# Feed-forward and HGRN/mLSTM token-mixer layer over 512 tokens

A Trainium2 kernel in Tile, and a series of changes to it. Each change is traced through the code, then its result is given.

The kernel keeps 512 tokens of width 1024 in SBUF as four row blocks, streams weights through raw rings, splits each into a high and a low part, and multiplies by three float32r products per tile. The mixer runs two heads types side by side: HGRN scores are built level by level in `hgrn_level` and merged into `self.sT` by `put`, while the mLSTM path forms scores in `self.pT` and per-chunk states in `self.C`. TensorE writes every product to `ps` tiles, eight one-bank PSUM slots of one tag, and ScalarE and VectorE read them out to SBUF. Generators split many stages into steps, and `fill` interleaves queued weight-product jobs between them. Tile derives semaphores and slot reuse from the tile accesses, and `until` steps the jobs until a named result exists.

## The inputs

The reference program's inputs, by name, type and shape:

~~~text
x: float32 [1, 512, 1024]
norm_pre: float32 [1, 3, 1024]
norm_post: float32 [1, 3, 1024]
ffn1_w_in: float32 [1, 1024, 5632]
ffn1_w_out: float32 [1, 2816, 1024]
w_mix_in: float32 [1, 1024, 3592]
conv_w: float32 [1, 4, 512]
conv_b: float32 [1, 512]
mlstm_gate_bias: float32 [1, 8]
hgrn_lb_logits: float32 [2, 512]
hgrn_norm: float32 [1, 512]
mlstm_norm: float32 [1, 512]
w_mix_out: float32 [1, 1024, 1024]
ffn2_w_in: float32 [1, 1024, 5632]
ffn2_w_out: float32 [1, 2816, 1024]
~~~

## The kernel

This version passes the check below. Parts that the changes do not touch are left out, as marked.

~~~python
from collections import deque
from contextlib import ExitStack, contextmanager
import concourse.bass as bass
import concourse.tile as tile
from concourse import mybir
from concourse.masks import make_identity
F32 = mybir.dt.float32
F32R = mybir.dt.float32r
AF = mybir.ActivationFunctionType
ALU = mybir.AluOpType
PSUM = bass.MemoryType.PSUM
P = 128
T = 512
D = 1024
FF = 2816
NT = T // P
ND = D // P
NF = FF // P
EPS = 1e-6
RAW, WBUF, PAD, LATE, NEAR = 3, 4, 128, 112, 48
PAIRS = NF // 2
HALF = T // 2
KH = ND // 2
FILL = (6, 5, 2, 2)
NH = 4
W = 512
HQ, HF, HI, HG, MQ, MV, MO, MG = 0, 512, 1024, 1536, 2048, 2560, 3072, 3584
LEVELS = (1, 64, 32, 16, 8, 4, 2)
TINY = 1e-37
I32 = mybir.dt.int32
HEAD = 3
HEADS = [("c1", 0), ("c3", 0), ("c2", 0), ("c4", 0), ("p1", 1), ("e1", 0), ("e3", 0)]
HEADS += [("e2", 0), ("p1", 2), ("p2", 1), ("e4", 0), ("p2", 2)]
ORDER = HEADS + [(p, 1) for p in ("p7", "p5", "p3", "p6")] + [("p5", 2), ("p7", 2), ("p3", 2), ("p4", 1), ("p6", 2)]
for _t in range(HEAD, PAIRS):
    if _t == HEAD:
        ORDER += [("p1", _t), ("p3", _t), ("p5", _t), ("p4", _t - 1)] + [(p, _t) for p in ("p7", "p6", "p2")]
    else:
        ORDER += [("p1", _t), ("p4", _t - 1)] + [(p, _t) for p in ("p3", "p5", "p7", "p6", "p2")]
class Load:
    def __init__(self, key, src, a, b, ring="raw", depth=3, ahead=3, group=None):
        self.key, self.src, self.a, self.b, self.ring, self.depth, self.ahead = key, src, a, b, ring, depth, ahead
        self.group = group
class Item:
    def __init__(self, key, loads, rows=None, adds=(), dst=None):
        self.key, self.loads, self.rows, self.adds, self.dst = key, loads, rows, adds, dst
        self.reads = {key, *(k for pair in adds for k in pair)}
class Layer:
    def __init__(self, ctx, tc, aps):
# ... lines 50 to 52 left out
        pool = lambda name, **kw: ctx.enter_context(tc.tile_pool(name=name, bufs=1, **kw))
# ... lines 54 to 56 left out
        self.ident = self.cp.tile([P, P], F32, name="ident")
        make_identity(nc, self.ident)
        self.nhalf = self.cp.tile([P, 8], F32, name="nhalf")
        nc.gpsimd.memset(self.nhalf, -0.5)
        self.xs = self.cp.tile([P, NT, D], F32, name="xs")
        self.xq = [self.cp.tile([P, 2, KH, HALF], F32R, name=f"xq{n}") for n in range(4)]
        self.prm = self.cp.tile([P, 36], F32, name="prm")
    def nm(self, s):
        self.uid += 1
        return f"{s}_{self.uid}"
    def ps(self):
        return self.psp.tile([P, 512], F32, tag="ps", bufs=8, name=self.nm("ps"))
    def col(self, n=1):
        return self.sp.tile([P, n], F32, tag=f"col{n}", bufs={1: 12}.get(n, 4), name=self.nm("col"))
    def gain(self, tag, row):
        g = self.cp.tile([P, D], F32, tag=tag, bufs=1, name=self.nm(tag))
        self.nc.sync.dma_start(g, row.broadcast_to([P, D]))
        return g
    def gain_pe(self, tag, row):
        nc = self.nc
        g = self.cp.tile([P, D], F32, tag=tag, bufs=1, name=self.nm(tag))
# ... lines 78 to 83 left out
        for h in range(2):
            ps = self.ps()
            v = slice(512 * h, 512 * h + 512)
            nc.tensor.matmul(ps, one, r[:, v], start=True, stop=True)
            nc.vector.tensor_copy(g[:, v], ps)
        return g
    def spin(self, n):
        for _ in range(n):
            self.nc.tensor.matmul(self.spare[:, :P], self.ident, self.ident, start=True, stop=True)
    def mm3(self, ps, sh, sl, mh, ml, start, stop, **kw):
        mm = self.nc.tensor.matmul
        mm(ps, sh, mh, start=start, stop=False, **kw)
        mm(ps, sh, ml, start=False, stop=False, **kw)
        mm(ps, sl, mh, start=False, stop=stop, **kw)
    def xop(self, k, part, t0, t1):
        q = self.xq[2 * (t0 // HALF) + k // KH]
        return q[:, part, k % KH, t0 % HALF : (t1 - 1) % HALF + 1]
    def weights(self, items):
# ... lines 102 to 113 left out
        for ld in order:
# ... lines 115 to 119 left out
            if ld.group is not None:
                latest[ld.group] = max(latest.get(ld.group, -1), at)
        for ld in order:
            self.due.setdefault(ats[ld] if ld.group is None else latest[ld.group], []).append(ld)
        self.first = {key: n[0] for key, n in users.items()}
        self.raw = {}
    def load_due(self, n):
        lds = self.due.pop(n, ())
        for ld in lds:
            pool = self.wp if ld.ring == "raw" else self.hpool
            self.raw[ld.key] = pool.tile([P, ld.a, ld.b], F32, tag=ld.ring, bufs=ld.depth, name=self.nm(ld.ring))
        for ld in sorted(lds, key=lambda ld: self.first[ld.key]):
            self.load(ld)
    def start_loads(self):
        lds = self.due[-1]
        self.due[-1] = []
        load, self.load = self.load, lambda ld: None
        self.due[-1] = lds
        self.load_due(-1)
        self.load = load
        return deque(sorted(lds, key=lambda ld: self.first[ld.key]))
    def load(self, ld):
        self.nc.sync.dma_start(self.raw[ld.key], ld.src)
    def split(self):
# ... lines 144 to 149 left out
        else:
            if self.wt is None:
                self.wt = self.wp.tile([P, 2 * D * WBUF + PAD], F32R, name="w")
            taken = {(n, late) for n, late, _ in self.slot.values()}
            fit = [(n, late) for late in (True, False) for n in self.free if (n - 1 if late else n + 1, not late) not in taken]
            n, late = next(f for f in fit if not f[1] or (it.key[0] == "mix" and b == 512))
            self.free.remove(n)
            o = PAD + 2 * D * n - 16 * late
# ... lines 158 to 166 left out
        else:
            for j in range(a):
                nc.scalar.activation(hi[:, j], raw[:, j], AF.Copy, scale=rows[:, j : j + 1])
            yield
            for j in range(a):
# ... lines 172 to 174 left out
        with self.behind(*self.hold):
            for out, other in it.adds:
                o, c = self.raw[out], self.raw[other]
                nc.gpsimd.tensor_tensor(o, o, c, op=ALU.add)
        self.load_due(self.done)
        self.done += 1
        yield
    def both(self, w):
        return w if isinstance(w, tuple) else (w[:, 0], w[:, 1])
    def place(self, t, a, late=False):
        o = LATE if late else 0
        return t[:, o : o + 2 * D].rearrange("p (b k t) -> p b k t", b=2, k=a)
    def feed(self, most=WBUF):
        while self.items and self.alive + sum(not own for _, own in self.ready) < most:
            for _ in self.split():
                pass
    def pull(self, feed=True):
        if feed:
            self.feed()
        w, own = self.ready.popleft()
        self.alive += not own
        return w
    def drop(self, w):
        self.alive -= 1
        self.free.append(self.slot.pop(id(w))[0])
    def rpow(self, ss, a, b):
        nc = self.nc
        n = ss.shape[1]
        m, r = self.col(n), self.col(n)
        nc.gpsimd.tensor_scalar(m, ss, a, b, op0=ALU.mult, op1=ALU.add)
        nc.gpsimd.tensor_tensor(r, m, self.nhalf[:, :n], op=ALU.pow)
        return r
    def turn(self, src, h):
        pt = self.ps()
        for c in range(4):
            k = 4 * h + c
            self.nc.tensor.transpose(pt[:, c * P : (c + 1) * P], src[:, k * P : (k + 1) * P], self.ident)
        return pt.rearrange("p (c t) -> p c t", c=4)
    def two(self, dst, i, src):
        v = slice((i % 2) * P, (i % 2 + 1) * P)
        self.nc.scalar.copy(dst[:, 0, :, v], src)
        self.nc.vector.tensor_tensor(dst[:, 1, :, v], src, dst[:, 0, :, v].bitcast(F32), op=ALU.subtract)
    def to_t(self, i, src, halves=(0, 1)):
        for h in halves:
            self.two(self.xq[2 * (i // 2) + h], i, self.turn(src, h))
# ... lines 220 to 263 left out
    def to_s(self, i, src):
        if i < 2:
            for h in range(2):
                g = self.part(i, h, src)
                for _ in range(3):
                    next(g)
                self.copies.append(g)
        else:
            self.gs.append(self.sums(i, src))
            next(self.gs[-1])
    def junk(self):
        return self.sp.tile([P, 512], F32, tag="junk", bufs=1, name=self.nm("junk"))
    def rms(self, halves, scale=1.0):
        nc = self.nc
        s2 = 1.0 / (scale * scale)
# ... lines 279 to 288 left out
    def pre(self, i, g):
# ... lines 290 to 294 left out
        else:
            xn = self.sp.tile([P, D], F32, tag="xn", bufs=1, name=self.nm("xn"))
# ... lines 297 to 300 left out
        return xn
    def post0(self, ps, g, scale):
        y = self.st("y")
        parts = [ps]
        rms = self.rms(parts, scale)
        next(rms)
        self.nc.vector.tensor_tensor(y, ps, g[:, :512], op=ALU.mult)
        return y, parts, rms
    def post1(self, i, y, parts, rms, ps, g):
        nc = self.nc
        parts.append(ps)
        next(rms)
        nc.vector.tensor_tensor(ps, ps, g[:, 512:], op=ALU.mult)
        r = next(rms)
        for h, v in enumerate((y, ps)):
            x = self.xs[:, i, 512 * h : 512 * h + 512]
            added = nc.vector.scalar_tensor_tensor(x, v, r, x, op0=ALU.mult, op1=ALU.add)
        self.added = [self.square, added]
    @contextmanager
    def behind(self, *instructions):
        with ExitStack() as stack:
            for i in instructions:
                stack.enter_context(self.tc.issue_after(i.ins))
            yield
    def last(self, mm, ys, acc, g, after, trans, head):
        for i in range(NT):
            for left in mm(i):
                if i == NT - 1 and left == 2:
                    trans(i - 2)
            self.post1(i, *ys[i], acc[i], g)
            after(i)
            if i == 2:
                trans(0)
        head(trans)
    def in_mm(self, ps, w, t0, t1):
        hs = [(t, t + HALF) for t in range(t0, t1, HALF)]
        for k in range(ND):
            self.in_k(ps, w, k, hs)
    def in_k(self, ps, w, k, hs):
        mm = self.nc.tensor.matmul
        for n, (a, b) in enumerate(((0, 0), (0, 1), (1, 0))):
            for m, (u0, u1) in enumerate(hs):
                mm(
                    ps[:, u0:u1], w[:, a, k, :], self.xop(k, b, u0, u1),
                    start=k + n + m == 0, stop=k == ND - 1 and n == 2, skip_group_check=True,
                )
    def head_mm(self, w):
        ps = self.ps()
        for m, (a, b) in enumerate(((0, 0), (1, 0), (0, 1))):
            for k in range(ND):
                self.nc.tensor.matmul(
                    ps[:, :HALF], w[:, a, k, :], self.xop(k, b, 0, HALF), start=m + k == 0, stop=m == 2 and k == ND - 1
                )
        self.head.append((w, ps))
    def head4(self, trans):
        self.head = []
        for n in range(4):
            self.head_mm(self.pull())
            if n in (0, 2):
                trans(2 + n // 2)
    def open_ffn(self, ctx):
        hp = self.hpool = ctx.enter_context(self.tc.tile_pool(name=self.nm("hp"), bufs=1))
        self.hf = hp.tile([P, NF, T], F32, name=self.nm("hf"))
        self.xf = [self.hf[:, j : j + 2, :].rearrange("p a (b t) -> p (a b) t", t=HALF) for j in (NF - 4, NF - 2)]
        sq = [hp.tile([P, 2 * D + PAD], F32R, tag="s", bufs=3, name=self.nm("sq")) for _ in range(3)]
# ... lines 366 to 375 left out
        self.hs, self.bank, self.later, self.u, self.q, self.had = deque(), {}, deque(), {}, {}, set()
    def prod(self, p, t, feed=True):
        w, left = self.held.pop("c" + p[1]) if p[0] == "e" else self.pull(feed), self.left[p]
        if p[0] == "c":
# ... lines 380 to 395 left out
    def half(self, t, n):
        return self.hf[:, 2 * t : 2 * t + 2, HALF * n : HALF * (n + 1)]
    def two_by(self, ps):
        return ps.rearrange("p (a t) -> p a t", a=2)
# ... lines 400 to 429 left out
    def lag(self):
        while self.later:
            self.later.popleft()()
    def holes(self):
        for _ in range(4):
            self.ps()
    def ffn_head(self, trans):
# ... lines 437 to 448 left out
        S = lambda: [next(g) for g in self.gs]
# ... lines 450 to 481 left out
        def prod():
            p, t = head.popleft()
            self.prod(p, t, False)
            return lambda: self.after(p, t)
# ... lines 486 to 531 left out
    def full_split(self):
        for _ in self.split():
            pass
    def ffn_in(self):
        for p, t in ORDER[len(HEADS) :]:
            self.feed()
            self.lag()
            self.prod(p, t)
            self.after(p, t)
            if t == PAIRS - 1 and p in ("p7", "p6"):
                self.hs.append(self.h_tile(len(self.hs)))
        self.feed()
        self.lag()
    def h_tile(self, k2, dst=None):
        t = dst
        if t is None:
            t = self.place(self.hpool.tile([P, 2 * D + PAD], F32R, tag="s", bufs=3, name=self.nm("hs")), 2)
        src = self.hf[:, 2 * k2 : 2 * k2 + 2, :]
        self.nc.scalar.copy(t[:, 0], src)
        self.nc.vector.tensor_tensor(t[:, 1], src, t[:, 0].bitcast(F32), op=ALU.subtract)
        return t
    def ffn_out(self, gpost_row, scale, after, trans, head):
        NK2, LAST = PAIRS, 4
        seq = [k2 for _ in range(2) for k2 in range(NK2)]
        hs = self.hs
        made = [len(hs)]
        def more(n):
            while made[0] < min(n, len(seq)):
                k2 = seq[made[0]]
                last = made[0] == len(seq) - 1
                dst = self.xq[3].rearrange("p b k t -> p b (k t)").rearrange("p b (k t) -> p b k t", k=2) if last else None
                hs.append(self.h_tile(k2, dst))
                made[0] += 1
        def out_mm(ps, w, h, k2, i):
            for kk in range(2):
                k = 2 * k2 + kk
                s = slice(i * P, (i + 1) * P)
                self.mm3(ps, h[:, 0, kk, s], h[:, 1, kk, s], w[:, 0, kk, :], w[:, 1, kk, :], k == 0, k == NF - 1)
# ... lines 570 to 594 left out
        def mm(i):
            for m, (k2, w) in enumerate(ws):
                out_mm(acc[i], w, hs[m], k2, i)
                if i == NT - 1:
                    self.drop(w)
                yield LAST - 1 - m
        self.last(mm, ys, acc, g, after, trans, head)
    def fill(self, n):
        for _ in range(n):
            while self.jobs:
                try:
                    next(self.jobs[0])
                    break
                except StopIteration:
                    self.jobs.popleft()
    def until(self, name):
        while name not in self.got:
            self.fill(1)
# ... lines 613 to 622 left out
    def t_mm(self, ps, w, k, kk, i):
        s = (i * P, (i + 1) * P)
        self.mm3(ps, self.xop(k, 0, *s), self.xop(k, 1, *s), w[:, 0, kk, :], w[:, 1, kk, :], k == 0, k == ND - 1)
# ... lines 626 to 644 left out
        def item(src, a, b, rows=None):
            key = ("mix", len(made))
            made.append(Item(key, [Load(key, src, a, b)], rows))
        def f(c0):
            for n in range(4):
                item(w[:, c0 + n * P : c0 + (n + 1) * P].rearrange("(k p) f -> p k f", p=P), ND, P)
        pair = lambda m, k2, c0: m[k2 * 2 * P : (k2 + 1) * 2 * P, c0 : c0 + 512].rearrange("(k p) d -> p k d", p=P)
        def t(c0):
            for k2 in range(4):
                item(pair(w, k2, c0), 2, 512)
# ... lines 655 to 659 left out
    def ffn_items(self, name, w_in, w_out):
# ... lines 661 to 673 left out
        def load(t, r, group=None):
            ring = ("raw", 3) if t % 2 == 0 and r != "c" else ("raw2", 5)
            k, c = int(r in "cd"), int(r in "bd")
            c0 = c * FF + t * 2 * P
            src = w_in[k * 4 * P : (k + 1) * 4 * P, c0 : c0 + 2 * P].rearrange("(k p) f -> p k f", p=P)
            return Load((name, t, r), src, KH, 2 * P, *ring, 8, group)
# ... lines 680 to 682 left out
        for p, t in ORDER:
            if p[0] == "e":
                continue
            dst = (lambda n=stay[p]: self.stay[n]) if p in stay else None
            made.append(Item((name, t, place[p]), own.get((p, t), ()), None, adds.get((p, t), ()), dst))
        for h in range(2):
            for k2 in range(PAIRS):
# ... lines 690 to 695 left out
    def small_params(self):
        nc = self.nc
        mc = self.cp
        rows = self.sp.tile([36, P], F32, tag="junk", bufs=1, name="rows")
# ... lines 700 to 704 left out
        pt = self.ps()
        nc.tensor.transpose(pt[:, :36], rows, self.ident[:36, :36])
        nc.vector.tensor_copy(self.prm, pt[:, :36])
        l0, l1 = self.prm[:, 20:24], self.prm[:, 24:28]
        mx, e0, e1 = self.col(4), self.col(4), self.col(4)
        nc.vector.tensor_tensor(mx, l0, l1, op=ALU.max)
# ... lines 711 to 713 left out
        nc.scalar.activation(e1, e1, AF.Exp)
        nc.vector.tensor_tensor(e1, e0, e1, op=ALU.add)
        nc.vector.reciprocal(e1, e1)
        self.lb = mc.tile([P, 4], F32, name="lb")
        nc.vector.tensor_tensor(self.lb, e0, e1, op=ALU.mult)
        self.oml = mc.tile([P, 4], F32, name="oml")
        nc.vector.tensor_scalar(self.oml, self.lb, -1.0, 1.0, op0=ALU.mult, op1=ALU.add)
        self.gb = mc.tile([36, 1], F32, name="gb")
        nc.gpsimd.memset(self.gb, 0.0)
        bias = self.mlstm_gate_bias[0].rearrange("(g h) -> g h", g=2)
        for g in range(2):
            nc.sync.dma_start(self.gb[32 * g : 32 * g + 4, :], bias[g].rearrange("(h o) -> h o", o=1))
        self.tiny = mc.tile([P, 1], F32, name="tiny")
        nc.gpsimd.memset(self.tiny, TINY)
        self.one = mc.tile([P, 1], F32, name="one")
        nc.gpsimd.memset(self.one, 1.0)
    def masks(self, mc, mb):
        nc = self.nc
        self.ones = mb.tile([P, P], F32R, name="ones")
        nc.gpsimd.tensor_copy(self.ones, self.one.broadcast_to([P, P]))
        self.mask = mb.tile([P, len(LEVELS), 64], I32, name="mask")
        nc.gpsimd.memset(self.mask, 1)
# ... lines 736 to 741 left out
        self.eye = mb.tile([P, P], I32, name="eye")
# ... lines 743 to 746 left out
        sel = mb.tile([4, 6, 2, 64], F32, tag="tmp", bufs=1, name="sel")
        nc.gpsimd.memset(sel, 1.0)
        self.sel = mc.tile([36, 6, P], F32R, name="selr")
# ... lines 750 to 758 left out
    def forget_gates(self, mb):
# ... lines 760 to 762 left out
        for p in range(2):
            f = (self.sp, mb)[p].tile([P, 2, T], F32, tag=("xn", "tmp")[p], bufs=1, name=self.nm("f"))
# ... lines 765 to 772 left out
        for p, f in enumerate(fs):
            for a in range(2):
                h = 2 * p + a
                nc.vector.tensor_scalar(
                    f[:, a], f[:, a], self.oml[:, h : h + 1], self.lb[:, h : h + 1], op0=ALU.mult, op1=ALU.add
                )
            kk = mb.tile([P, 2, T], F32, tag="kk", bufs=2, name=self.nm("kk"))
            nc.vector.tensor_scalar(kk, f, -1.0, 1.0, op0=ALU.mult, op1=ALU.add)
            nc.scalar.activation(f, f, AF.Ln)
            self.kk.append(kk)
            self.fill(4)
        for p, f in enumerate(fs):
            G = mb.tile([P, 2, T], F32, tag="G", bufs=2, name=self.nm("G"))
            for a in range(2):
                for c in range(NT):
                    s = slice(c * P, (c + 1) * P)
                    nc.vector.tensor_tensor_scan(G[:, a, s], self.one.broadcast_to([P, P]), f[:, a, s], 0.0, op0=ALU.mult, op1=ALU.add)
            self.G.append(G)
            self.fill(4)
    def st(self, name, n=512, dt=F32):
        return self.sp.tile([P, n], dt, tag="st", bufs=4, name=self.nm(name))
    def hgrn_decays(self, p):
        nc = self.nc
        G, H = self.G[p], self.kk[p]
        nc.scalar.activation(H, H, AF.Ln, bias=self.tiny)
        nc.vector.tensor_tensor(H, G, H, op=ALU.subtract)
        chunks = lambda t: t.rearrange("p a (c t) -> p (a c) t", c=NT)
# ... lines 800 to 806 left out
        d = self.sp.tile([P, 2, T], F32, tag="xn", bufs=1, name=self.nm("ek"))
        nc.vector.tensor_tensor(chunks(d), end.broadcast_to([P, 8, P]), chunks(H), op=ALU.subtract)
        nc.scalar.activation(d, d, AF.Exp)
        return d
    def hgrn_edges(self, p, d):
        nc = self.nc
        qd = self.qd[:, 2 * p : 2 * p + 2, :]
        nc.vector.tensor_tensor(qd, self.q[p][:, :, P:], qd, op=ALU.mult)
        for a in range(2):
            pt = self.ps()
            for c in range(NT - 1):
                nc.tensor.transpose(pt[:, c * P : (c + 1) * P], d[:, a, c * P : (c + 1) * P], self.ident)
            nc.scalar.copy(self.kdt[:, 2 * p + a, :], pt[:, : 3 * P])
    def hgrn_lowest(self, p):
# ... lines 821 to 825 left out
        hi, lo = (by_a(self.cp.tile([P, D], F32R, tag=tag, bufs=1, name=self.nm(tag))) for tag in ("gpre", "gpost"))
        one = self.sp.tile([P, 2, T], F32, tag="xn", bufs=1, name=self.nm("one"))
# ... lines 828 to 838 left out
        for ops in ((hi[:, 0], lo[:, 0]), (hi[:, 1], lo[:, 1]), (nhi, nlo)):
            sc = self.ps()
            for n, m in enumerate(ops):
                nc.tensor.matmul(sc, self.ones, m, start=n == 0, stop=n == 1)
            scs.append(sc)
        yield
        for a in range(2):
            h = 2 * p + a
            nc.vector.copy_predicated(
                self.sT[:, 4 * h : 4 * h + 4, :], self.eye[:, None, :].broadcast_to([P, NT, P]),
                scs[a].rearrange("p (n s) -> p n s", s=P),
            )
        self.put(p, 0, scs[2])
        yield
    def put(self, p, n, sc):
        c = LEVELS[n]
        so = self.sT[:, 8 * p : 8 * p + 8, :].rearrange("p n (b two c) -> p n b two c", two=2, c=c)[:, :, :, 1, :]
        if c >= 32:
            sc3 = sc.rearrange("p (n b c) -> p n b c", n=8, c=c)
            for b in range(64 // c):
                r = slice(2 * c * b, 2 * c * b + c)
                self.nc.scalar.copy(so[r, :, b], sc3[r, :, b])
            return
        mk = self.mask[:, n : n + 1, :].broadcast_to([P, 8, 64]).rearrange("p n (b c) -> p n b c", c=c)
        self.nc.vector.copy_predicated(so, mk, sc.rearrange("p (n b c) -> p n b c", n=8, c=c))
    def hgrn_level(self, p, n, ke):
        nc = self.nc
        c = LEVELS[n]
        q, kk, G = self.q[p], self.kk[p], self.G[p]
        flat = lambda t: t.rearrange("p a t -> p (a t)")
        blk = lambda t: flat(t).rearrange("p (b two c) -> p b two c", two=2, c=c)
        qe = self.st("qe")
        qe3 = qe.rearrange("p (b c) -> p b c", c=c)
        el = self.st("el")
        el3 = el.rearrange("p (b c) -> p b c", c=c)
        ref = blk(G)[:, :, 0, c - 1 : c].broadcast_to([P, 512 // c, c])
        nc.vector.tensor_tensor(qe3, blk(G)[:, :, 1, :], ref, op=ALU.subtract)
        nc.vector.tensor_tensor(el3, ref, blk(kk)[:, :, 0, :], op=ALU.subtract)
        nc.scalar.activation(qe, qe, AF.Exp)
        nc.scalar.activation(blk(ke)[:, :, 0, :], el3, AF.Exp)
        yield
        nc.vector.tensor_tensor(qe3, qe3, blk(q)[:, :, 1, :], op=ALU.mult)
        yield
        sc = self.ps()
        k8, q8 = flat(ke).rearrange("p (n s) -> p n s", s=P), qe.rearrange("p (n u) -> p n u", u=64)
        for m in range(8):
            for b in range(1 if c < 32 else 64 // c):
                r = slice(2 * c * b, 2 * c * b + c) if c >= 32 else slice(0, P)
                u = slice(c * b, c * b + c) if c >= 32 else slice(0, 64)
                nc.tensor.matmul(
                    sc[r, 64 * m + u.start : 64 * m + u.stop], k8[:, m, r], q8[:, m, u], start=True, stop=True,
                    skip_group_check=True,
                )
        yield
        self.put(p, n, sc)
        yield
    def hgrn_levels(self, p, kes, per, then=lambda: None):
        L = [self.hgrn_lowest(p)] + [self.hgrn_level(p, n, kes[n % 2]) for n in range(1, len(LEVELS))]
        N = len(L)
        next(L[0])
        next(L[0])
        self.fill(per // 2)
        next(L[0])
        d = self.hgrn_decays(p)
        self.fill(per // 2)
        next(L[1])
        next(L[0])
# ... lines 906 to 918 left out
    def hgrn_states(self):
        nc = self.nc
        for c in range(NT - 1):
            ps = self.ps()
            for h in range(NH):
                nc.tensor.matmul(
                    ps[:, h * P : (h + 1) * P], self.kdt[:, h, c * P : (c + 1) * P], self.vh[:, c, h, :], start=True, stop=True
                )
            if c == 0:
                nc.vector.tensor_copy(self.S[:, :, 0, :], ps.rearrange("p (h v) -> p h v", h=NH))
            else:
                for h in range(NH):
                    nc.vector.scalar_tensor_tensor(
                        self.S[:, h, c, :], self.S[:, h, c - 1, :], self.eend[:, 4 * h + c : 4 * h + c + 1],
                        ps[:, h * P : (h + 1) * P], op0=ALU.mult, op1=ALU.add,
                    )
            self.fill(2)
    def gate_weights(self, mc, mb):
        nc = self.nc
        raw = mb.tile([P, ND, 8], F32, name="graw")
        nc.sync.dma_start(raw, self.w_mix_in[0][:, MG : MG + 8].rearrange("(k p) f -> p k f", p=P))
        self.gw = mb.tile([P, ND, 100], F32R, name="gw")
# ... lines 941 to 946 left out
    def job_rows(self):
        ps = self.ps()[:100]
        for k in range(ND):
            for n in range(2):
                for m in range(2):
                    v = slice(HALF * m, HALF * (m + 1))
                    self.nc.tensor.matmul(
                        ps[:, v], self.gw[:, k, :], self.xop(k, n, HALF * m, HALF * (m + 1)),
                        start=k + n + m == 0, stop=k == ND - 1 and n == 1, skip_group_check=True,
                    )
            if k % 2 == 1 and k < ND - 1:
                yield
        self.z = self.mb.tile([36, 2, T], F32, tag="tmp", bufs=1, name="z")
        self.nc.scalar.copy(self.z[:, 1], ps[64:100])
        self.nc.vector.scalar_tensor_tensor(self.z[:, 0], ps[0:36], self.gb, self.z[:, 1], op0=ALU.add, op1=ALU.add)
        self.got.add("rows")
        yield
    def gate_rows(self, mc):
# ... lines 965 to 967 left out
        t = self.sp.tile([P, T], F32, tag="junk", bufs=1, name="rowt")
        M, B = t[0:4], t[32:36]
        nc.vector.scalar_tensor_tensor(lf, x, -1.0, x, op0=ALU.mult, op1=ALU.min)
        nc.scalar.activation(lf, lf, AF.Exp)
        nc.scalar.activation(lf, lf, AF.Ln, bias=1.0)
        self.fill(3)
        nc.vector.scalar_tensor_tensor(lf, x, 0.0, lf, op0=ALU.min, op1=ALU.subtract)
        nc.vector.tensor_tensor_scan(B, self.one[32:36].broadcast_to([4, T]), lf, 0.0, op0=ALU.mult, op1=ALU.add)
        nc.vector.tensor_copy(b, B)
        nc.vector.tensor_tensor(i, i, b, op=ALU.subtract)
        nc.vector.tensor_tensor_scan(M, i, i, 0.0, op0=ALU.max, op1=ALU.max)
        self.fill(3)
        nm = mc.tile([36, T], F32R, name="nm2")
# ... lines 981 to 983 left out
        self.nm2 = nm
        nc.vector.tensor_tensor(b, b, M, op=ALU.add)
        nc.scalar.activation(b, b, AF.Exp, scale=-1.0)
        self.fill(1)
        def by_tokens():
            pt = self.ps()
            for c in range(NT):
                s = slice(c * P, (c + 1) * P)
                nc.tensor.transpose(pt[:, 4 * c : 4 * c + 4], i[:, s], self.ident[:4, :4])
                nc.tensor.transpose(pt[:, 16 + 4 * c : 20 + 4 * c], b[:, s], self.ident[:4, :4])
            self.aT = mc.tile([P, NT, NH], F32, name="aT")
            self.emT = mc.tile([P, NT, NH], F32, name="emT")
            nc.vector.tensor_copy(self.aT, pt[:, 0:16].rearrange("p (c h) -> p c h", c=NT))
            nc.vector.tensor_copy(self.emT, pt[:, 16:32].rearrange("p (c h) -> p c h", c=NT))
        return by_tokens
    def neg_m(self, n):
        ps = self.ps()
        mm = self.nc.tensor.matmul
        mm(ps, self.sel[:, n, :], self.nm2, start=True, stop=True)
        return ps
    def conv(self, n, ps):
        nc = self.nc
        x = self.st("cx")
        nc.scalar.copy(x, ps)
        tap = lambda j: self.prm[:, 4 * j + n : 4 * j + n + 1]
        y = self.qk[:, n, :]
        nc.vector.tensor_scalar(y, x, tap(3), self.prm[:, 16 + n : 17 + n], op0=ALU.mult, op1=ALU.add)
        for j in range(3):
            s = 3 - j
            nc.vector.scalar_tensor_tensor(y[:, s:], x[:, : T - s], tap(j), y[:, s:], op0=ALU.mult, op1=ALU.add)
    def mlstm_pair(self, p):
        nc = self.nc
        es = []
        for h in (2 * p, 2 * p + 1):
            nm = self.neg_m(h)
            nm4 = nm.rearrange("p (c t) -> p c t", c=NT)
            e = self.st("e")
            e4 = e.rearrange("p (c t) -> p c t", c=NT)
            nc.vector.tensor_tensor(e4, nm4, self.aT[:, :, h : h + 1].broadcast_to([P, NT, P]), op=ALU.add)
            nc.vector.tensor_copy(self.nend[:, h, :].rearrange("p (c o) -> p c o", o=1), nm4[:, :, P - 1 : P])
            nc.vector.tensor_scalar(e, e, 0.0, None, op0=ALU.min)
            nc.scalar.activation(e, e, AF.Exp)
# ... lines 1026 to 1031 left out
        for c in range(NT):
            s = slice(c * P, (c + 1) * P)
            for a in range(2):
                o = slice(64 * a, 64 * a + 64)
                nc.tensor.matmul(scs[a][:, s], self.qk[o, 2 + p, s], self.qk[o, p, s], start=True, stop=True)
        yield
        for a in range(2):
            nc.vector.scalar_tensor_tensor(self.pT[:, 2 * p + a, :], scs[a], 0.125, es[a], op0=ALU.mult, op1=ALU.mult)
        yield
    def mlstm_scores(self, mc):
        nc = self.nc
        self.nend = mc.tile([P, NH, NT], F32, name="nend")
        self.pT = mc.tile([P, NH, T], F32, name="pT")
        H = [self.mlstm_pair(p) for p in range(2)]
# ... lines 1046 to 1056 left out
        w = mc.tile([P, NT, NH], F32, name="w")
        nc.vector.tensor_tensor(w, self.aT, self.nend.rearrange("p h c -> p c h"), op=ALU.add)
        nc.scalar.activation(w, w, AF.Exp)
        self.qdm = mc.tile([P, 2, 3 * P], F32, name="qdm")
        self.kw = mc.tile([P, 2, 3, P], F32, name="kw")
        self.C = mc.tile([P, 2, 3, 258], F32, name="C")
        nc.gpsimd.memset(self.C, 0.0)
        dcs = []
        for p in range(2):
# ... lines 1066 to 1070 left out
            nc.vector.tensor_tensor(
                d.rearrange("p (c t) -> p c t", c=3), n4[:, 1:, :], n4[:, :3, P - 1 : P].broadcast_to([P, 3, P]), op=ALU.subtract
            )
            nc.scalar.activation(d, d, AF.Exp)
# ... lines 1075 to 1081 left out
            nc.vector.tensor_copy(wp.rearrange("p (c a) -> p c a", a=2), w[:, :3, 2 * p : 2 * p + 2])
            pt = self.ps()
            for c in range(3):
                nc.tensor.transpose(pt[:, c * P : (c + 1) * P], self.qk[:, 2 + p, c * P : (c + 1) * P], self.ident)
            nc.vector.tensor_tensor(
                self.kw[:, p].rearrange("p c (a d) -> p (c a) d", a=2),
                pt[:, : 3 * P].rearrange("p (n d) -> p n d", d=64),
                wp[:, :, None].broadcast_to([P, 6, 64]),
                op=ALU.mult,
            )
            nc.vector.scalar_tensor_tensor(self.qdm[:, p, :], self.qk[:, p, P:], 0.125, d, op0=ALU.mult, op1=ALU.mult)
            self.fill(3)
        for c in range(3):
            for p in range(2):
                ps = self.ps()
                nc.tensor.matmul(
                    ps[:, :258], self.kw[:, p, c, :], self.vm[:, c, 2 * p : 2 * p + 2, :].rearrange("p a v -> p (a v)"),
                    start=True, stop=True,
                )
                for a in range(2):
                    r = slice(64 * a, 64 * a + 64)
                    v = slice(129 * a, 129 * a + 129)
                    if c == 0:
                        nc.vector.tensor_copy(self.C[r, p, 0, v], ps[r, v])
                    else:
                        nc.vector.scalar_tensor_tensor(
                            self.C[r, p, c, v], self.C[r, p, c - 1, v], dcs[p][r, c - 1 : c], ps[r, v], op0=ALU.mult, op1=ALU.add
                        )
            self.fill(2)
    def hgrn_values(self, c):
        nc = self.nc
        ph = self.ps()
        for h in range(NH):
            o = ph[:, h * P : (h + 1) * P]
            nc.tensor.matmul(o, self.sT[:, 4 * h + c, :], self.vh[:, c, h, :], start=True, stop=c == 0)
            if c:
                nc.tensor.matmul(o, self.qd[:, h, (c - 1) * P : c * P], self.S[:, h, c - 1, :], start=False, stop=True)
        sq = self.sp.tile([P, 512], F32, tag="junk", bufs=1, name=self.nm("sq"))
        nc.scalar.activation(sq, ph, AF.Square)
        yield
        ss = self.col(4)
        nc.vector.tensor_reduce(ss, sq.rearrange("p (h v) -> p h v", h=4), axis=mybir.AxisListType.X, op=ALU.add)
        f = self.rpow(ss, 1.0 / P, EPS)
        yield
        y = self.y[:, c, :W]
        for h in range(NH):
            v = slice(h * P, (h + 1) * P)
            nc.vector.scalar_tensor_tensor(y[:, v], ph[:, v], f[:, h : h + 1], y[:, v], op0=ALU.mult, op1=ALU.mult)
        yield
    def mlstm_values(self, c):
        nc = self.nc
        s = slice(c * P, (c + 1) * P)
        pm = []
        for p in range(2):
            ps = self.ps()
            if c:
                nc.tensor.matmul(ps[:, :258], self.qdm[:, p, (c - 1) * P : c * P], self.C[:, p, c - 1, :], start=True, stop=False)
            for a in range(2):
                o = ps[:, 129 * a : 129 * a + 129]
                nc.tensor.matmul(o, self.pT[:, 2 * p + a, s], self.vm[:, c, 2 * p + a, :], start=c == 0, stop=c == 0 or a == 1)
            pm.append(ps[:, :258].rearrange("p (a v) -> p a v", a=2))
        sq = self.sp.tile([P, 512], F32, tag="junk", bufs=1, name=self.nm("sq"))
        den, ab, ss, r = self.col(4), self.col(4), self.col(4), self.col(4)
        for p in range(2):
            nc.scalar.activation(sq[:, 256 * p : 256 * p + 256].rearrange("p (a v) -> p a v", a=2), pm[p][:, :, :P], AF.Square)
        yield
        for p in range(2):
            nc.vector.tensor_copy(den[:, 2 * p : 2 * p + 2].rearrange("p (a o) -> p a o", o=1), pm[p][:, :, P : P + 1])
        nc.vector.tensor_reduce(ss, sq.rearrange("p (h v) -> p h v", h=4), axis=mybir.AxisListType.X, op=ALU.add)
        nc.vector.scalar_tensor_tensor(ab, den, -1.0, den, op0=ALU.mult, op1=ALU.max)
        nc.vector.tensor_tensor(ab, ab, self.emT[:, c, :], op=ALU.max)
        nc.vector.reciprocal(r, ab)
        nc.vector.tensor_tensor(ss, ss, r, op=ALU.mult)
        nc.vector.tensor_tensor(ss, ss, r, op=ALU.mult)
        f = self.rpow(ss, 1.0 / P, EPS)
        nc.gpsimd.tensor_tensor(f, f, r, op=ALU.mult)
        yield
        for p in range(2):
            nc.vector.tensor_tensor(
                self.y[:, c, W + 256 * p : W + 256 * p + 256].rearrange("p (a v) -> p a v", a=2),
                pm[p][:, :, :P],
                f[:, 2 * p : 2 * p + 2].rearrange("p (a o) -> p a o", o=1).broadcast_to([P, 2, P]),
                op=ALU.mult,
            )
        yield
    def chunks(self, make, n):
        G = [make(c) for c in range(NT)]
        for s in range(NT + 2):
            for back in (2, 1, 0):
                if 0 <= s - back < NT:
                    next(G[s - back])
            self.fill(n)
    def mixer(self):
        nc, tc = self.nc, self.tc
        self.got, self.jobs = set(), deque()
        with tc.tile_pool(name="ma", bufs=1) as ma:
            self.vh = ma.tile([P, NT, NH, P], F32, name="vh")
            self.vm = ma.tile([P, NT, NH, 129], F32, name="vm")
            self.qk = ma.tile([P, NT, T], F32, name="qk")
            self.sT = ma.tile([P, 16, P], F32, name="sT")
            self.qd = ma.tile([P, NH, 3 * P], F32, name="qd")
            self.kdt = ma.tile([P, NH, 3 * P], F32, name="kdt")
            self.S = self.kdt.rearrange("p h (c v) -> p h c v", v=P)
            self.eend = ma.tile([P, 16], F32, name="eend")
            with tc.tile_pool(name="mb", bufs=1) as mb:
                self.mb = mb
                kes = [mb.tile([P, 2, T], F32, name=f"ke{n}") for n in range(2)]
                self.q = [mb.tile([P, 2, T], F32, tag="q", bufs=2, name=f"q{p}") for p in range(2)]
# ... lines 1190 to 1196 left out
                self.jobs.append(
                    self.job_t("mv", lambda i, ps: nc.scalar.copy(self.vm[:, i, :, :P], ps.rearrange("p (h v) -> p h v", h=NH)))
                )
                with tc.issue_after(self.pow.ins):
# ... lines 1201 to 1204 left out
                with tc.issue_after(self.pow.ins):
                    nc.gpsimd.memset(self.sT, 0.0)
                    self.masks(ma, mb)
                    nc.gpsimd.memset(self.vm[:, :, :, P : P + 1], 1.0)
                self.until("hq3")
                for n in range(NH):
                    nc.scalar.activation(self.q[n // 2][:, n % 2], qps[n], AF.Silu)
                self.hgrn_levels(0, kes, FILL[0])
                self.until("rows")
                nc.scalar.activation(self.qk, self.qk, AF.Silu)
                self.hgrn_levels(1, kes, FILL[1], self.gate_rows(ma))
            with tc.tile_pool(name="mc", bufs=1) as mc:
                self.y = mc.tile([P, NT, D], F32, name="y")
# ... lines 1218 to 1221 left out
                self.jobs.append(self.job_t("mo", self.gate_mo))
                self.chunks(self.mlstm_values, FILL[2])
                self.until("hg")
                self.chunks(self.hgrn_values, FILL[3])
                self.until("mo")
                for i in range(NT):
                    self.to_t(i, self.y[:, i], (0,))
                self.mix_out0()
    def gate_mo(self, i, ps):
        nc = self.nc
        g = self.st("mo")
        nc.scalar.activation(g, ps, AF.Sigmoid)
        y = self.y[:, i, W:]
        nc.vector.tensor_tensor(y, y, g, op=ALU.mult)
# ... lines 1236 to 1251 left out
    def mix_out1(self, *then):
        acc = [self.ps() for _ in range(NT)]
        ws = [self.pull() for _ in range(4)]
        def mm4(i):
            for k2, w in enumerate(ws):
                for kk in range(2):
                    self.t_mm(acc[i], w, 2 * k2 + kk, kk, i)
                if i == NT - 1:
                    self.drop(w)
                yield 3 - k2
        self.last(mm4, self.ys, acc, self.g, *then)
def layer(tc, aps):
    with ExitStack() as ctx:
        L = Layer(ctx, tc, aps)
# ... lines 1266 to 1273 left out
        def norm(i, row=None):
            if i == 0 and row is not None:
                gp[0] = L.gain("gpre", pre[row : row + 1, :])
            xn[i] = L.pre(i, gp[0])
        def trans(i):
            L.to_t(i, xn[i])
        def trans_s(i):
            L.to_s(i, xn[i])
        def store(i):
            for h in range(2):
                v = slice(512 * h, 512 * h + 512)
                nc.sync.dma_start(out[0, i * P : (i + 1) * P, v], L.xs[:, i, v])
        with ExitStack() as f1:
            L.open_ffn(f1)
            with tc.manual_schedule():
                first = L.start_loads()
                gp[0] = L.gain_pe("gpre", pre[0:1, :])
                for i in range(NT):
                    for h in range(2):
                        v = slice(512 * h, 512 * h + 512)
                        (nc.scalar if i < 2 and h else nc.sync).dma_start(L.xs[:, i, v], x[0, i * P : (i + 1) * P, v])
                    if i:
# ... lines 1296 to 1310 left out
_INS = [
# ... lines 1312 to 1314 left out
_OUTS = [((1, 512, 1024), "float32")]
def kernel(**inputs):
# ... lines 1317 to 1320 left out
    from concourse.bass_utils import run_bass_kernel_spmd as _run
    nc = _bacc.Bacc("TRN2", target_bir_lowering=False, num_devices=1)
    arrays, args = {}, []
    for name in _INS:
        a = _np.ascontiguousarray(inputs[name])
        arrays[f"in_{name}_dram"] = a
        args.append(nc.dram_tensor(f"in_{name}_dram", a.shape, _mybir.dt.from_np(a.dtype), kind="ExternalInput").ap())
    for i, (shape, dtype) in enumerate(_OUTS):
        dt = _mybir.dt.from_np(_np.dtype(dtype))
        args.append(nc.dram_tensor(f"out_{i}_dram", shape, dt, kind="ExternalOutput").ap())
# ... lines 1331 to 1335 left out
~~~

## The check

Each version is built for the chip and then run in the instruction-level simulator with its race detector on. The run must end, and the outputs must be finite and agree with the reference within bounds. A version can fail by a data race (a PSUM bank conflict among them), a semaphore race, a deadlock, NaN or inf, wrong values, a read of memory that it has not written, or a refusal by the build. The simulator fills memory that was never written with NaN and refuses most reads of bytes that still belong to an earlier tile. Tile gives a tile its slot at its first write; tiles of one tag take their slots in the order in which the code first writes them, while other ready work may be reordered; a deadlock over slots is found when the kernel is built.

## Change 1, to the kernel above

~~~diff
--- before.py
+++ after.py
@@ -21,7 +21,7 @@
 PAIRS = NF // 2
 HALF = T // 2
 KH = ND // 2
-FILL = (6, 5, 2, 2)
+FILL = (7, 5, 2, 2)
 NH = 4
 W = 512
 HQ, HF, HI, HG, MQ, MV, MO, MG = 0, 512, 1024, 1536, 2048, 2560, 3072, 3584
@@ -853,7 +853,7 @@
     def put(self, p, n, sc):
         c = LEVELS[n]
         so = self.sT[:, 8 * p : 8 * p + 8, :].rearrange("p n (b two c) -> p n b two c", two=2, c=c)[:, :, :, 1, :]
-        if c >= 32:
+        if c >= 16:
             sc3 = sc.rearrange("p (n b c) -> p n b c", n=8, c=c)
             for b in range(64 // c):
                 r = slice(2 * c * b, 2 * c * b + c)
@@ -881,13 +881,14 @@
         yield
         sc = self.ps()
         k8, q8 = flat(ke).rearrange("p (n s) -> p n s", s=P), qe.rearrange("p (n u) -> p n u", u=64)
+        r, u = {64: (32, 64), 32: (32, 32), 16: (16, 16)}.get(c, (32, 64))
+        blocks = [(0, 0), (32, 0)] if c == 64 else [(2 * c * b, b) for b in range(64 // c)] if c >= 16 else [(32 * b, 0) for b in range(4)]
         for m in range(8):
-            for b in range(1 if c < 32 else 64 // c):
-                r = slice(2 * c * b, 2 * c * b + c) if c >= 32 else slice(0, P)
-                u = slice(c * b, c * b + c) if c >= 32 else slice(0, 64)
+            for s0, b in blocks:
+                v = slice(64 * m + u * b, 64 * m + u * b + u)
                 nc.tensor.matmul(
-                    sc[r, 64 * m + u.start : 64 * m + u.stop], k8[:, m, r], q8[:, m, u], start=True, stop=True,
-                    skip_group_check=True,
+                    sc[s0 : s0 + r, v], k8[:, m, s0 : s0 + r], q8[:, m, u * b : u * b + u],
+                    start=True, stop=True, skip_group_check=True,
                 )
         yield
         self.put(p, n, sc)
@@ -1007,7 +1008,7 @@
         nc.scalar.copy(x, ps)
         tap = lambda j: self.prm[:, 4 * j + n : 4 * j + n + 1]
         y = self.qk[:, n, :]
-        nc.vector.tensor_scalar(y, x, tap(3), self.prm[:, 16 + n : 17 + n], op0=ALU.mult, op1=ALU.add)
+        nc.scalar.activation(y, ps, AF.Identity, scale=tap(3), bias=self.prm[:, 16 + n : 17 + n])
         for j in range(3):
             s = 3 - j
             nc.vector.scalar_tensor_tensor(y[:, s:], x[:, : T - s], tap(j), y[:, s:], op0=ALU.mult, op1=ALU.add)
@@ -1094,10 +1095,11 @@
         for c in range(3):
             for p in range(2):
                 ps = self.ps()
-                nc.tensor.matmul(
-                    ps[:, :258], self.kw[:, p, c, :], self.vm[:, c, 2 * p : 2 * p + 2, :].rearrange("p a v -> p (a v)"),
-                    start=True, stop=True,
-                )
+                for a in range(2):
+                    r, v = slice(64 * a, 64 * a + 64), slice(129 * a, 129 * a + 129)
+                    nc.tensor.matmul(
+                        ps[r, v], self.kw[:, p, c, r], self.vm[:, c, 2 * p + a, :], start=True, stop=True, skip_group_check=True
+                    )
                 for a in range(2):
                     r = slice(64 * a, 64 * a + 64)
                     v = slice(129 * a, 129 * a + 129)
@@ -1131,15 +1133,21 @@
     def mlstm_values(self, c):
         nc = self.nc
         s = slice(c * P, (c + 1) * P)
-        pm = []
+        banks = [self.ps() for _ in range(2)]
+        if c:
+            for p, a in ((0, 0), (1, 1), (1, 0), (0, 1)):
+                r, v = slice(64 * a, 64 * a + 64), slice(129 * a, 129 * a + 129)
+                nc.tensor.matmul(
+                    banks[p][:, v], self.qdm[r, p, (c - 1) * P : c * P], self.C[r, p, c - 1, v],
+                    start=True, stop=False, skip_group_check=True,
+                )
         for p in range(2):
-            ps = self.ps()
-            if c:
-                nc.tensor.matmul(ps[:, :258], self.qdm[:, p, (c - 1) * P : c * P], self.C[:, p, c - 1, :], start=True, stop=False)
             for a in range(2):
-                o = ps[:, 129 * a : 129 * a + 129]
-                nc.tensor.matmul(o, self.pT[:, 2 * p + a, s], self.vm[:, c, 2 * p + a, :], start=c == 0, stop=c == 0 or a == 1)
-            pm.append(ps[:, :258].rearrange("p (a v) -> p a v", a=2))
+                o = banks[p][:, 129 * a : 129 * a + 129]
+                nc.tensor.matmul(
+                    o, self.pT[:, 2 * p + a, s], self.vm[:, c, 2 * p + a, :], start=c == 0, stop=True, skip_group_check=True
+                )
+        pm = [ps[:, :258].rearrange("p (a v) -> p a v", a=2) for ps in banks]
         sq = self.sp.tile([P, 512], F32, tag="junk", bufs=1, name=self.nm("sq"))
         den, ab, ss, r = self.col(4), self.col(4), self.col(4), self.col(4)
         for p in range(2):
~~~

The change raises `FILL[0]`, cuts the matmuls of `hgrn_level`, the `self.C` update and `mlstm_values` into blocks, lets `put` copy at `c == 16`, and starts `conv` on ScalarE. Two things are to be checked: whether `put` reads only parts of `sc` that the block matmuls wrote, and whether each carry product in `banks` is still marked written when its `start=False` `pT` matmul runs.

At `c == 16`, `blocks` holds (32b, b) for b = 0..3, so the matmuls write rows 32b to 32b+15 at columns 64m+16b to 64m+16b+15. `put` copies there, and `sc3[r, :, b]` names the same rows and columns. At 64 and 32 the blocks cover the copied parts, and below 16 four blocks fill all of `sc`. This place holds.

The carry loop runs `((0, 0), (1, 1), (1, 0), (0, 1))`. At c = 1, (1, 1) multiplies SBUF rows 64:128 into `banks[1]` columns 129:258, and the next matmul, (1, 0), multiplies rows 0:64 into columns 0:129. Both write all 128 partitions of one bank. The Trainium skill's page "PSUM — Partial Sum Buffer" says that different row tiles must not write one bank at the same time and that software must order them. These two run concurrently, so they collide.

A second fault is that (1, 0)'s `start=True` clears the bits of (1, 1)'s columns, so the `pT` matmul would overwrite that carry. It comes later than the collision.

Verdict: it fails with a data race.

Result: the version failed with a data race.

~~~text
PsumBankConflict: PSUM bank conflict (core 0): PE WRITE(ps_468_5412) and the earlier PE WRITE(ps_468_5412) both use PSUM bank 1, partitions 0-31, and nothing orders them: the earlier instruction is PE instruction #3780 and engine PE is only synchronized with PE instructions through #3758. PSUM collision: two Tensor Engine matmuls from different row tiles (stationary operands at SBUF partitions 64 and 0, tiling mode 64x128) write the same PSUM bank quadrant (partitions 0-127 and 0-127) without ordering. The PE array runs different row tiles of one tiling mode concurrently; on trn2 this is NRT error 1004 (PSUM_COLLISION) at 4 or more fp32 columns per matmul and silently wrong sums at 1-2 columns. Order the two with a semaphore wait, or put them on different banks. (neuron-cc's scheduler fences such pairs, in a pass concourse does not run; Tile serializes the accesses to each PSUM bank.)
[cut]
~~~

## Change 2, to the kernel above

~~~diff
--- before.py
+++ after.py
@@ -1094,10 +1094,11 @@
         for c in range(3):
             for p in range(2):
                 ps = self.ps()
-                nc.tensor.matmul(
-                    ps[:, :258], self.kw[:, p, c, :], self.vm[:, c, 2 * p : 2 * p + 2, :].rearrange("p a v -> p (a v)"),
-                    start=True, stop=True,
-                )
+                for a in range(2):
+                    r, v = slice(64 * a, 64 * a + 64), slice(129 * a, 129 * a + 129)
+                    nc.tensor.matmul(
+                        ps[r, v], self.kw[:, p, c, r], self.vm[:, c, 2 * p + a, :], start=True, stop=True, skip_group_check=True
+                    )
                 for a in range(2):
                     r = slice(64 * a, 64 * a + 64)
                     v = slice(129 * a, 129 * a + 129)
~~~

The change replaces the one 128-row, 258-column matmul that feeds each `self.C` update with two matmuls, one per head, each writing its own 64 rows and 129 columns of `ps`. Two things are to be checked: whether the updates of `self.C` read only the blocks `ps[r, v]` that these matmuls write, and whether the second `start=True` in the bank leaves the first block's data intact.

The two matmuls write `ps[0:64, 0:129]` and `ps[64:128, 129:258]`, each from `self.kw[:, p, c, r]` and `self.vm[:, c, 2 * p + a, :]`, so block a is head 2p+a's product over 128 tokens. The next loop defines the same `r` and `v`, and both `tensor_copy` at c = 0 and `scalar_tensor_tensor` afterwards read no other part of `ps` than `ps[r, v]`. The two cross blocks of `ps` are unwritten and unread. `self.C` keeps the zeros of `nc.gpsimd.memset(self.C, 0.0)` in its cross blocks, which `mlstm_values` relies on when it multiplies `self.C[:, p, c - 1, :]` whole.

The Trainium skill's page "PSUM — Partial Sum Buffer" says that a first matmul clears written bits, not data, over the bank and the quadrants it writes. Block 1 writes partitions 64:128, and block 0 lies in 0:64. No `start=False` matmul follows in this tile, so the bits are not consulted. Both matmuls use all 128 array rows, so they are not different row tiles; they are different column tiles, which may share a bank on disjoint partitions.

Verdict: it passes the check.

Result: the version passed the check.

## Change 3, on top of change 2

This one passes the check and is taken as given; later changes start from it.

~~~diff
--- before.py
+++ after.py
@@ -21,7 +21,7 @@
 PAIRS = NF // 2
 HALF = T // 2
 KH = ND // 2
-FILL = (6, 5, 2, 2)
+FILL = (7, 5, 2, 2)
 NH = 4
 W = 512
 HQ, HF, HI, HG, MQ, MV, MO, MG = 0, 512, 1024, 1536, 2048, 2560, 3072, 3584
@@ -853,7 +853,7 @@
     def put(self, p, n, sc):
         c = LEVELS[n]
         so = self.sT[:, 8 * p : 8 * p + 8, :].rearrange("p n (b two c) -> p n b two c", two=2, c=c)[:, :, :, 1, :]
-        if c >= 32:
+        if c >= 16:
             sc3 = sc.rearrange("p (n b c) -> p n b c", n=8, c=c)
             for b in range(64 // c):
                 r = slice(2 * c * b, 2 * c * b + c)
@@ -881,13 +881,14 @@
         yield
         sc = self.ps()
         k8, q8 = flat(ke).rearrange("p (n s) -> p n s", s=P), qe.rearrange("p (n u) -> p n u", u=64)
+        r, u = {64: (32, 64), 32: (32, 32), 16: (16, 16)}.get(c, (32, 64))
+        blocks = [(0, 0), (32, 0)] if c == 64 else [(2 * c * b, b) for b in range(64 // c)] if c >= 16 else [(32 * b, 0) for b in range(4)]
         for m in range(8):
-            for b in range(1 if c < 32 else 64 // c):
-                r = slice(2 * c * b, 2 * c * b + c) if c >= 32 else slice(0, P)
-                u = slice(c * b, c * b + c) if c >= 32 else slice(0, 64)
+            for s0, b in blocks:
+                v = slice(64 * m + u * b, 64 * m + u * b + u)
                 nc.tensor.matmul(
-                    sc[r, 64 * m + u.start : 64 * m + u.stop], k8[:, m, r], q8[:, m, u], start=True, stop=True,
-                    skip_group_check=True,
+                    sc[s0 : s0 + r, v], k8[:, m, s0 : s0 + r], q8[:, m, u * b : u * b + u],
+                    start=True, stop=True, skip_group_check=True,
                 )
         yield
         self.put(p, n, sc)
@@ -1007,7 +1008,7 @@
         nc.scalar.copy(x, ps)
         tap = lambda j: self.prm[:, 4 * j + n : 4 * j + n + 1]
         y = self.qk[:, n, :]
-        nc.vector.tensor_scalar(y, x, tap(3), self.prm[:, 16 + n : 17 + n], op0=ALU.mult, op1=ALU.add)
+        nc.scalar.activation(y, ps, AF.Identity, scale=tap(3), bias=self.prm[:, 16 + n : 17 + n])
         for j in range(3):
             s = 3 - j
             nc.vector.scalar_tensor_tensor(y[:, s:], x[:, : T - s], tap(j), y[:, s:], op0=ALU.mult, op1=ALU.add)
@@ -1132,22 +1133,30 @@
     def mlstm_values(self, c):
         nc = self.nc
         s = slice(c * P, (c + 1) * P)
-        pm = []
-        for p in range(2):
-            ps = self.ps()
-            if c:
-                nc.tensor.matmul(ps[:, :258], self.qdm[:, p, (c - 1) * P : c * P], self.C[:, p, c - 1, :], start=True, stop=False)
-            for a in range(2):
-                o = ps[:, 129 * a : 129 * a + 129]
-                nc.tensor.matmul(o, self.pT[:, 2 * p + a, s], self.vm[:, c, 2 * p + a, :], start=c == 0, stop=c == 0 or a == 1)
-            pm.append(ps[:, :258].rearrange("p (a v) -> p a v", a=2))
+        banks = [self.ps() for _ in range(2)]
+        if c:
+            for p in range(2):
+                for a in range(2):
+                    r = slice(64 * a, 64 * a + 64)
+                    nc.tensor.matmul(
+                        banks[a][:, 129 * p : 129 * p + 129], self.qdm[r, p, (c - 1) * P : c * P],
+                        self.C[r, p, c - 1, 129 * a : 129 * a + 129], start=p == 0, stop=False, skip_group_check=True,
+                    )
+        for a in range(2):
+            for p in range(2):
+                o = banks[a][:, 129 * p : 129 * p + 129]
+                nc.tensor.matmul(
+                    o, self.pT[:, 2 * p + a, s], self.vm[:, c, 2 * p + a, :], start=c == 0, stop=True, skip_group_check=True
+                )
+        pm = [ps[:, :258].rearrange("p (q v) -> p q v", q=2) for ps in banks]
+        of = lambda t, a: t.rearrange("p (q a v) -> p a q v", q=2, a=2)[:, a]
         sq = self.sp.tile([P, 512], F32, tag="junk", bufs=1, name=self.nm("sq"))
         den, ab, ss, r = self.col(4), self.col(4), self.col(4), self.col(4)
         for p in range(2):
-            nc.scalar.activation(sq[:, 256 * p : 256 * p + 256].rearrange("p (a v) -> p a v", a=2), pm[p][:, :, :P], AF.Square)
+            nc.scalar.activation(of(sq, p), pm[p][:, :, :P], AF.Square)
         yield
         for p in range(2):
-            nc.vector.tensor_copy(den[:, 2 * p : 2 * p + 2].rearrange("p (a o) -> p a o", o=1), pm[p][:, :, P : P + 1])
+            nc.vector.tensor_copy(of(den, p), pm[p][:, :, P : P + 1])
         nc.vector.tensor_reduce(ss, sq.rearrange("p (h v) -> p h v", h=4), axis=mybir.AxisListType.X, op=ALU.add)
         nc.vector.scalar_tensor_tensor(ab, den, -1.0, den, op0=ALU.mult, op1=ALU.max)
         nc.vector.tensor_tensor(ab, ab, self.emT[:, c, :], op=ALU.max)
@@ -1159,9 +1168,9 @@
         yield
         for p in range(2):
             nc.vector.tensor_tensor(
-                self.y[:, c, W + 256 * p : W + 256 * p + 256].rearrange("p (a v) -> p a v", a=2),
+                of(self.y[:, c, W:], p),
                 pm[p][:, :, :P],
-                f[:, 2 * p : 2 * p + 2].rearrange("p (a o) -> p a o", o=1).broadcast_to([P, 2, P]),
+                of(f, p).broadcast_to([P, 2, P]),
                 op=ALU.mult,
             )
         yield
~~~

## Change 4, on top of change 3

~~~diff
--- before.py
+++ after.py
@@ -1095,11 +1095,10 @@
         for c in range(3):
             for p in range(2):
                 ps = self.ps()
-                for a in range(2):
-                    r, v = slice(64 * a, 64 * a + 64), slice(129 * a, 129 * a + 129)
-                    nc.tensor.matmul(
-                        ps[r, v], self.kw[:, p, c, r], self.vm[:, c, 2 * p + a, :], start=True, stop=True, skip_group_check=True
-                    )
+                nc.tensor.matmul(
+                    ps[:, :258], self.kw[:, p, c, :], self.vm[:, c, 2 * p : 2 * p + 2, :].rearrange("p a v -> p (a v)"),
+                    start=True, stop=True,
+                )
                 for a in range(2):
                     r = slice(64 * a, 64 * a + 64)
                     v = slice(129 * a, 129 * a + 129)
~~~

The change puts back one full matmul over both heads, 128 rows by 258 columns, in place of the two per-head matmuls that feed each `self.C` update. Two things are to be checked: whether the blocks `ps[r, v]` hold the same per-head products as before, and whether the cross-head blocks of `ps` stay out of every part of `self.C` that `mlstm_values` reads.

`self.vm[:, c, 2 * p : 2 * p + 2, :]` flattened by `"p a v -> p (a v)"` puts head 2p at columns 0:129 and head 2p+1 at 129:258. `self.kw[:, p, c, :]` has head 2p+a at columns 64a:64a+64, and those columns become output rows 64a:64a+64. So `ps[r, v]` is `self.kw[:, p, c, r]` transposed times head 2p+a's values, the product that the two smaller matmuls formed. One `start=True` write covers all 258 columns, 1032 bytes of a 2 KiB bank, and nothing accumulates onto it.

`ps[0:64, 129:258]` and `ps[64:128, 0:129]` now hold products that mix two heads. The update loop indexes `ps`, `self.C[r, p, c, v]` and `self.C[r, p, c - 1, v]` with one `a`, so it reads neither block and writes only the two matching blocks of `self.C`. `mlstm_values` reads `self.C[r, p, c - 1, 129 * a : 129 * a + 129]` with `r` at 64a, again the matching blocks alone. The mixed products reach no result.

Verdict: it passes the check.

Result: the version passed the check.

## Change 5, on top of change 3

~~~diff
--- before.py
+++ after.py
@@ -1140,7 +1140,7 @@
                     r = slice(64 * a, 64 * a + 64)
                     nc.tensor.matmul(
                         banks[a][:, 129 * p : 129 * p + 129], self.qdm[r, p, (c - 1) * P : c * P],
-                        self.C[r, p, c - 1, 129 * a : 129 * a + 129], start=p == 0, stop=False, skip_group_check=True,
+                        self.C[r, p, c - 1, 129 * a : 129 * a + 129], start=True, stop=False, skip_group_check=True,
                     )
         for a in range(2):
             for p in range(2):
~~~

The change sets `start=True` on both carry matmuls that write each `banks[a]` in `mlstm_values`, where only the one with `p == 0` had it. Two things are to be checked: whether columns `129:258` of `banks[a]` receive the `p == 1` carry product alone, and whether the `p == 0` carry product is still marked written when its `start=False` `pT` matmul runs.

The p = 1 carry writes `banks[a][:, 129:258]` with `start=True`. A first matmul overwrites the elements it addresses, so these columns hold that product alone and their bits are set. The first place holds.

The p = 0 carry was written before it into columns 0:129 of the same bank, over all 128 partitions. The Trainium skill's page "PSUM — Partial Sum Buffer" says that a first matmul clears the written bits of the whole 2 KiB bank on every quadrant it touches, and leaves data in place. The p = 1 matmul touches all four quadrants, so it clears the bits of columns 0:129 and sets only those of 129:258.

For c of 1 to 3 the `pT` matmul of p = 0 runs with `start=c == 0`, which is false. It finds clear bits in columns 0:129 and overwrites instead of adding. Heads 0 and 1, which are 2p+a for p = 0, lose the state from all earlier chunks in both the 128 value columns and the denominator column. No error is raised, and `self.y` is wrong for tokens 128 to 511.

Verdict: it gives wrong values.

Result: the version gave wrong values.

~~~text
output 0 (1, 512, 1024): relative error 9.608e-02 (under 2e-2 is asked for); farthest at (0, 385, 418): 0.7286702394485474 for -2.243913412094116
~~~

## Change 6, on top of change 3

~~~diff
--- before.py
+++ after.py
@@ -1168,9 +1168,9 @@
         yield
         for p in range(2):
             nc.vector.tensor_tensor(
-                of(self.y[:, c, W:], p),
+                self.y[:, c, W + 256 * p : W + 256 * p + 256].rearrange("p (a v) -> p a v", a=2),
                 pm[p][:, :, :P],
-                of(f, p).broadcast_to([P, 2, P]),
+                f[:, 2 * p : 2 * p + 2].rearrange("p (a o) -> p a o", o=1).broadcast_to([P, 2, P]),
                 op=ALU.mult,
             )
         yield
~~~

The change makes the last multiply of `mlstm_values` take `self.y` and `f` in slices of two adjacent heads instead of through `of`. Two things are to be checked: whether the two passes together write every column of `self.y[:, c, W:]` once, and whether the heads held in `pm[p]` are the heads that the slices of `self.y` and `f` name.

The two passes write `self.y` columns W to W+255 and W+256 to W+511, so all 512 columns are written once and finite. The first place holds.

`banks[a][:, 129 * p : 129 * p + 129]` receives `self.pT[:, 2 * p + a, s]` times the values of head 2p+a. `pm[0]` therefore holds heads 0 and 2, and `pm[1]` holds heads 1 and 3. The multiply pairs `pm[p][:, q]`, head 2q+p, with `self.y` columns W+256p+128q and with `f` column 2p+q, which both name head 2p+q.

For (p, q) = (0, 0) and (1, 1) the two agree, on heads 0 and 3. For (0, 1) head 2's values are scaled by `f` of head 1 and stored as head 1. For (1, 0) head 1's values are scaled by `f` of head 2 and stored as head 2. `f` itself is in true head order, since `sq` and `den` are still filled through `of`. Columns W+128 to W+383 of `self.y` are thus swapped and wrongly normalised in all four chunks, and `gate_mo` and the output product use them.

Verdict: it gives wrong values.

Result: the version gave wrong values.

~~~text
output 0 (1, 512, 1024): relative error 5.616e-01 (under 2e-2 is asked for); farthest at (0, 167, 963): -2.1486082077026367 for 3.439669132232666
~~~
